# A change to a kernel

A Trainium2 kernel in raw Bass. Each change is traced through the code before it is run; then its result is given, and at the end why.

## The inputs

From the reference program:

~~~python
D_MODEL = 1024
BATCH = 1
SEQ = 256
DEPTH = 1
DEC_BATCH = 8
DEC_SEQ = 4
PAST_LEN = 1024
PAGE_SIZE = 128
MIX_W = D_MODEL
POOL_W = MIX_W // 2
POOL_WINDOWS = (2, 4, 8, 16)
N_POOL_GROUPS = 4
POOL_GW = POOL_W // N_POOL_GROUPS
POOL_STATE = 15
ATT_W = MIX_W - POOL_W
HEAD_DIM = 128
N_HEADS = ATT_W // HEAD_DIM
IDX_HEADS = 8
IDX_DIM = 64
TOPK_MAX = 256
ROPE_THETA = 10000.0
Q_BLOCK = 128
N_KEYS = 128
N_EXPERTS = N_KEYS * N_KEYS
PEER_HEADS = 8
PEER_TOPK = 16
PEER_QDIM = 256
PEER_HALF = PEER_QDIM // 2
PEER_BLOCK = 128
EPS = 1e-6
SPLIT_SIZES = (POOL_W, N_HEADS * HEAD_DIM, HEAD_DIM, HEAD_DIM, IDX_HEADS * IDX_DIM, IDX_DIM, IDX_HEADS)
IN_W = POOL_W + N_HEADS * HEAD_DIM + 2 * HEAD_DIM + IDX_HEADS * IDX_DIM + IDX_DIM + IDX_HEADS
kernel_name = "hybrid_pool_dsa_peer_step"
_drawn_inputs = setup_inputs
def setup_inputs(seed: int = 0) -> dict:
    key = jax.random.key(seed)
    ks = jax.random.split(key, 24)
    f32 = jnp.float32
    n_pages = PAST_LEN // PAGE_SIZE
    n_used = DEC_BATCH * n_pages
    n_pool = (n_used * 5 + 3) // 4
    nrm = lambda k, shape, s: jax.random.normal(k, shape, f32) * s
    perm = jax.random.permutation(ks[0], n_pool)[:n_used]
    return {
        "x_prompt": nrm(ks[1], (BATCH, SEQ, D_MODEL), 1.0),
        "x_sample": nrm(ks[2], (DEC_BATCH, DEC_SEQ, D_MODEL), 1.0),
        "cache_k": nrm(ks[3], (DEPTH, n_pool, PAGE_SIZE, HEAD_DIM), 1.0),
        "cache_v": nrm(ks[4], (DEPTH, n_pool, PAGE_SIZE, HEAD_DIM), 1.0),
        "cache_ik": nrm(ks[5], (DEPTH, n_pool, PAGE_SIZE, IDX_DIM), 1.0),
        "state_pool": nrm(ks[6], (DEPTH, DEC_BATCH, POOL_STATE, POOL_W), 1.0),
        "page_table": perm.reshape(DEC_BATCH, n_pages).astype(jnp.int32),
        "norm1_g": 1.0 + nrm(ks[7], (DEPTH, D_MODEL), 0.02),
        "w_in": nrm(ks[8], (DEPTH, D_MODEL, IN_W), D_MODEL ** -0.5),
        "q_norm_g": 1.0 + nrm(ks[9], (DEPTH, HEAD_DIM), 0.02),
        "k_norm_g": 1.0 + nrm(ks[10], (DEPTH, HEAD_DIM), 0.02),
        "w_pool": nrm(ks[11], (DEPTH, N_POOL_GROUPS, POOL_GW, POOL_GW), POOL_GW ** -0.5),
        "pool_scale": 1.0 + nrm(ks[12], (DEPTH, POOL_W), 0.1),
        "w_o": nrm(ks[13], (DEPTH, MIX_W, D_MODEL), MIX_W ** -0.5),
        "norm2_g": 1.0 + nrm(ks[14], (DEPTH, D_MODEL), 0.02),
        "w_pq": nrm(ks[15], (DEPTH, D_MODEL, PEER_HEADS * PEER_QDIM), D_MODEL ** -0.5),
        "sub_keys": nrm(ks[16], (DEPTH, PEER_HEADS, 2, N_KEYS, PEER_HALF), PEER_HALF ** -0.5),
        "expert_u": nrm(ks[17], (DEPTH, N_EXPERTS, D_MODEL), D_MODEL ** -0.5),
        "expert_v": nrm(ks[18], (DEPTH, N_EXPERTS, D_MODEL), 0.35),
    }
def setup_inputs(seed=0):
    import zlib
    import numpy as np
    out = dict(_drawn_inputs(seed))
    spreads = {}
    factors = {'q_norm_g': 5.968, 'norm2_g': 2.8}
    for name, (base, spread) in spreads.items():
        noise = np.random.default_rng([zlib.crc32(name.encode()), seed]).standard_normal(out[name].shape)
        drawn = base * np.exp(spread * noise) if base else spread * noise
        out[name] = __import__('jax').numpy.asarray(drawn.astype(out[name].dtype))
    for name, factor in factors.items():
        out[name] = (out[name] * factor).astype(out[name].dtype)
    return out
~~~

## The kernel

This version passes the check below. Parts that the changes do not touch are left out, as marked.

~~~python
from contextlib import ExitStack
import numpy as np
import concourse.bass as bass
from concourse import mybir
ALU = mybir.AluOpType
ACT = mybir.ActivationFunctionType
AX = mybir.AxisListType.X
F32 = mybir.dt.float32
F32R = mybir.dt.float32r
BF16 = mybir.dt.bfloat16
I32 = mybir.dt.int32
U32 = mybir.dt.uint32
P = 128
BANK = 512
EPS = 1e-6
THETA = 10000.0
NEG = -1e30
TAKEN = -3e38
WINDOWS = (2, 4, 8, 16)
def shape_constants(SEQ, DB, DS, PAST, NH, HD, IH, ID, NST):
    NT = SEQ + DB * DS
    pos = np.concatenate([np.arange(SEQ), np.tile(PAST + np.arange(DS), DB)]).astype(np.float32)
    tabs = []
    for dim in (HD, ID):
        half = dim // 2
        inv = (np.float32(THETA) ** (-np.arange(half, dtype=np.float32) / np.float32(half))).astype(np.float32)
        ang = pos[:, None] * inv[None, :]
        tabs += [np.cos(ang), np.sin(ang)]
    rope = np.concatenate(tabs, axis=1).astype(np.float32)
    NW = len(WINDOWS)
    band = np.zeros((SEQ, NW, SEQ), np.float32)
    band_state = np.zeros((DB * NST, NW, DB * DS), np.float32)
    band_new = np.zeros((DB * DS, NW, DB * DS), np.float32)
    for g, w in enumerate(WINDOWS):
        for t in range(SEQ):
            lo = max(0, t + 1 - w)
            band[lo:t + 1, g, t] = 1.0 / min(t + 1, w)
            band[t, g, t] -= 1.0
        for b in range(DB):
            for s in range(DS):
                for r in range(NST + s + 1 - w, NST + s + 1):
                    if r < NST:
                        band_state[b * NST + r, g, b * DS + s] = 1.0 / w
                    else:
# ... lines 45 to 51 stand in the diff
        for j in range(4):
            for h in range(IH):
                for s in range(DS):
# ... lines 55 to 60 stand in the diff
class Named(dict):
    def __init__(self, nc, ctx):
# ... lines 63 to 66 left out
def hybrid_kernel(nc, x_t, cache_kt, cache_v, cache_ikt, state_pool, page_table, gain_cols, head_gains,
# ... lines 68 to 71 left out
    DB, NPG = page_table.shape
    SEQ = k_prompt.shape[2]
    DS = k_sample.shape[2]
    D = x_t.shape[0] * x_t.shape[1]
    HD, PAGE = cache_kt.shape[2:]
    ID = cache_ikt.shape[2]
    NPOOL = cache_kt.shape[1]
    PAST = NPG * PAGE
    NST, PW = state_pool.shape[2:]
    NG = w_pool.shape[1]
    NH = (D - PW) // HD
    NK = keys_t.shape[2]
    RH = keys_t.shape[1] // 2
    IN_W = 4 * w_in_blocks.shape[3]
    ZQ = IN_W // 4
    IH = (IN_W - PW - NH * HD - 2 * HD - ID) // (ID + 1)
    TK = 16
    KC = D // P
    NS = DB * DS
    NT = SEQ + NS
    TILES = ((0, P), (P, P), (SEQ, NS))
    KEYS = PAST + DS
    KSEL_P = min(256, SEQ // 4)
    KSEL_S = min(256, KEYS // 4)
    SC = float(HD) ** -0.5
    RSLOTS = 2 * RH
# ... lines 98 to 106 left out
    psum = ctx.enter_context(nc.psum_tensor("psum", [P, 8, BANK], F32))
# ... lines 108 to 110 left out
    def at(name, off, shape, dt=F32):
        n = int(np.prod(shape[1:])) * (2 if dt == BF16 else 4)
        assert off * 4 + n <= WORDS * 4, (name, off, n, WORDS)
        high[0] = max(high[0], off * 4 + n)
        return nc.alloc_sbuf_tensor_at(name, shape, dt, offset=base + off * 4)
    cur = [0]
    def take(name, shape, dt=F32):
        n = (int(np.prod(shape[1:])) * (2 if dt == BF16 else 4) + 31) // 32 * 8
        t = at(name, cur[0], shape, dt)
        cur[0] += n
        return t
# ... lines 122 to 124 left out
    NU = NK
# ... lines 126 to 128 left out
    small = take("small", [P, 64])
# ... lines 130 to 144 left out
    cur[0] = W0
# ... lines 146 to 162 left out
    cur[0] = W0 + DB * NPG * HD
# ... lines 164 to 176 left out
    assert cur[0] <= Z0
    cur[0] = Z0
    z = take("z", [P, 3, IN_W])
    keysT = take("keysT", [P, RSLOTS, NK])
    A1 = cur[0]
    iqT = at("iqT", A1, [P, IH // 2, SEQ])
    ikT_p = at("ikT_p", A1 + IH // 2 * SEQ, [P, SEQ])
    sq2 = at("sq2", A1, [P, KC, NT])
# ... lines 185 to 188 left out
    assert cur[0] <= F0 + NK * NT
    cur[0] = F0 + NK * NT
    hT = at("hT", cur[0], [P, KC, NT])
# ... lines 192 to 209 stand in the diff
    rstd_b = take("rstd_b", [P, NT])
    ik_new = take("ik_new", [64, NS])
    w_fold = take("w_fold", [P, 2, NS])
    pnew = take("pnew", [P, 2, NS])
    assert cur[0] <= F0 + NK * NT + 10 * D
    cur[0] = F0 + NK * NT + 10 * D
# ... lines 216 to 221 left out
    assert cur[0] <= F0 + NK * NT + 10 * D + 2 * KC * NT
    cur[0] = F0 + NK * NT + 10 * D + 2 * KC * NT
# ... lines 224 to 230 stand in the diff
    cur[0] = T0
    cand = take("cand", [P, 2, 2, TK, TK])
    slots = take("slots", [P, 3, 3, RH, TK])
    picked = take("picked", [P, RH * TK, TK])
    assert cur[0] <= W0 + DB * NPG * HD
    hit = take("hit", [P, RH * TK, TK], BF16)
    cur[0] = Z0 + 2 * RSLOTS * NK
    sv = take("sv", [P, 3, RSLOTS, TK])
    fv = take("fv", [P, 3, RH, TK])
    q_rows = take("q_rows", [P, 2, P])
    assert cur[0] <= Z0 + 3 * IN_W
    cur[0] = D0
    si = take("si", [P, 3, RSLOTS, TK], U32)
    fi = take("fi", [P, 3, RH, TK], U32)
    q_tr = at("q_tr", F0 + 28 * SEQ, [P, 4, P])
    assert cur[0] <= F0 + NK * NT
    cur[0] = F0
# ... lines 248 to 269 left out
    cur[0] = H0
# ... lines 271 to 283 left out
    S = Named(nc, ctx)
# ... lines 285 to 357 left out
    def rs_copy(act, copy, q4):
        act.wait_ge(S["rs_psum"], 4 * q4 + 4)
        for t in range(2):
            a = copy(sr[:, t, 4 * q4:4 * q4 + 4, :].rearrange("p a b -> p (a b)"), psum[:, 4 + t, :])
        a.then_inc(S["rs_copied"], 1)
    with nc.Block() as block:
# ... lines 364 to 485 left out
        def _(pe):
# ... lines 487 to 512 left out
            for k in range(KC):
                pe.wait_ge(S["hT_ready"], k + 1)
                pe.wait_ge(S[f"w_in_in{k}"], 32)
                for j in range(4):
                    mm = pe.matmul(psum[32 * j:32 * j + 32, 0, 0:ZQ], hT[:, k, SEQ:NT],
                                   w_cols(j, k), start=(k == 0), stop=(k == KC - 1),
                                   tile_position=(0, 32 * j), skip_group_check=True)
# ... lines 520 to 527 left out
            def scores_s(g, q, keys, new, banks):
                for lo, w, bank in ((0, BANK, banks[0]), (BANK, BANK, banks[1]), (PAST, DS, banks[2])):
                    for j in range(4):
                        k = new(4 * g + j) if lo == PAST else keys(4 * g + j)[:, lo:lo + w]
                        mm = pe.matmul(psum[32 * j:32 * j + 32, bank, 0:w],
                                       q[:, 4 * g + j].rearrange("p h s -> p (h s)"), k, start=True, stop=True,
                                       skip_group_check=True, tile_position=(0, 32 * j))
                return mm
            z_prompt(2)
            pe.wait_ge(S["rstd_half"], 1)
# ... lines 538 to 557 left out
            for g in range(2):
                if g:
                    pe.wait_ge(S["idx_s_relu"], 1)
                scores_s(g, iq_s, lambda b: ikT[:, b, :], lambda b: ik_new[:, b * DS:(b + 1) * DS],
                         (0, 1, 2)).then_inc(S["idx_g_done"], 1)
                if g == 0:
# ... lines 564 to 573 stand in the diff
                n = P
                pe.wait_ge(S["rope_done"], t + 2)
# ... lines 576 to 584 left out
            pe.wait_ge(S["score_s_copied"], 1)
            prompt_heads(0)
            z_prompt(6)
            def prompt_idx(t):
# ... lines 589 to 591 left out
                for h in range(IH // 2):
                    for half in range(2):
                        rows = slice(ID * half, ID * (half + 1))
# ... lines 595 to 707 left out
            def rq(r, first=0, last=KC):
                if first == 0:
                    slice_in(KC + r)
                    if r == 1:
                        pe.wait_ge(S["log_s_copied"], 1)
                    if r >= 2:
                        pe.wait_ge(S["rq_copied"], r - 1)
                for k in range(first, last):
                    if r == 0:
                        pe.wait_ge(S["h2_ready"], k + 1)
                    mm = pe.matmul(psum[:, r % 2, 0:SEQ], w_slice[:, (KC + r) % SLICES, k, :], h2[:, k, 0:SEQ],
                                   start=(k == 0), stop=(k == KC - 1))
                if last == KC:
                    mm.then_inc(S["rq_psum"], 1)
            def rs(r):
                pe.wait_ge(S["rq_copied"], r + 1)
                if r == 0:
                    pe.wait_ge(S["keys_in"], 16)
                    pe.wait_ge(S["log_s_copied"], 2)
                q4 = r // 4
                if r % 4 == 0 and r >= 4:
                    pe.wait_ge(S["rs_copied"], q4)
                for t in range(2):
                    mm = pe.matmul(psum[:, 4 + t, (r % 4) * NK:(r % 4 + 1) * NK], q_ring[:, r % 2, t * P:(t + 1) * P],
                                   keysT[:, r, :], start=True, stop=True)
# ... lines 733 to 742 stand in the diff
                if g:
                    pe.wait_ge(S["sT_copied"], 1)
                for n in range(NPG):
                    tr(psum[:, 2 + n // 4, (n % 4) * P:(n % 4 + 1) * P], log_s[:, g, n * P:(n + 1) * P])
                tr(psum[0:NS, 6 + g, P:2 * P], pnew[:, g, :]).then_inc(S["sT_psum"], 1)
            def sample_values(g):
                pe.wait_ge(S["v_in"], 16 * DB * NPG)
                pe.wait_ge(S["sT_copied"], g + 1)
                for n in range(-1, NPG):
                    for j in range(4):
                        rows = slice(32 * j, 32 * j + 32)
                        a, b = ((pnewT[:, g, rows], z[0:NS, 2, O_V:O_V + HD]) if n < 0 else
                                ((probT_s, probT)[g][:, n, rows], v_cache[:, 4 * g + j, n, :]))
                        mm = pe.matmul(psum[rows, 6 + g, 0:HD], a, b, start=(n < 0), stop=(n == NPG - 1),
                                       tile_position=(0, 32 * j), skip_group_check=True)
                mm.then_inc(S["ys_psum"], 1)
            def sample_heads():
                for g in range(2):
                    pe.wait_ge(S["ys_rows_copied"], g + 1)
                    tr(psum[:, 2 + g, 0:P], ys_rows[:, g, :]).then_inc(S["ysT_psum"], 1)
            def sample_wo():
                pe.wait_ge(S["w_o_in"], 16 * KC)
                pe.wait_ge(S["ys_copied"], 2)
                for k in range(KC):
                    for j in range(4):
                        mm = pe.matmul(psum[32 * j:32 * j + 32, 6, 0:2 * P], catT[:, k, SEQ:NT],
                                       w_o_sb[:, 4 * (k // 4) + j, :, k % 4, :], start=(k == 0), stop=(k == KC - 1),
                                       tile_position=(0, 32 * j), skip_group_check=True)
                mm.then_inc(S["wo_s_psum"], 1)
            def sample_wo_t():
                pe.wait_ge(S["wo_rows_copied"], 1)
                for a in range(2):
                    mm = tr(psum[:, 7, a * P:(a + 1) * P], wo_rows[:, a, :])
                mm.then_inc(S["wo_sT_psum"], 1)
            def sample_ssq():
                pe.wait_ge(S["sq_summed"], 2)
                pe.matmul(psum[:, 2, 0:NS], ones[:, :], rstd_b[:, SEQ:NT], start=True, stop=True
                          ).then_inc(S["ssq_done"], 1)
# ... lines 781 to 813 stand in the diff
                for j in range(4):
                    slice_in(KC + RSLOTS + 4 * i + j)
                if i:
                    pe.wait_ge(S["rq_s_copied"], i)
                for k in range(KC):
                    for j in range(4):
                        mm = pe.matmul(psum[32 * j:32 * j + 32, 6, 0:P], h2[:, k, SEQ:NT], w_slice[:, j, k, :],
                                       start=(k == 0), stop=(k == KC - 1), tile_position=(0, 32 * j),
                                       skip_group_check=True)
# ... lines 823 to 828 left out
            def rs_s():
                pe.wait_ge(S["q_tr_copied"], 4)
                for j in range(4):
                    for i in range(4):
                        mm = pe.matmul(psum[32 * i:32 * i + 32, 0, j * NK:(j + 1) * NK],
                                       q_tr[:, i, 32 * j:32 * j + 32], keysT[:, 4 * i + j, :], start=True, stop=True,
                                       skip_group_check=True, tile_position=(0, 32 * i))
# ... lines 836 to 954 left out
        def _(act):
            def copy(out, in_):
                return act.activation(out, in_, ACT.Copy)
# ... lines 958 to 960 left out
            act.wait_ge(S["rstd_half"], 1)
            act.activation(rstd_a[:, 0:12], rstd_b[:, 0:12], ACT.Sqrt).then_inc(S["rstd_root"], 1)
            act.wait_ge(S["gains_in"], 16 * len(gain_loads))
            ik_loads(act, W_IK[0] + W_IK[1], W_IK[2])
            def head_root(i, n):
                act.wait_ge(S["head_var"], i + 1)
                act.activation(small[0:n, 16:16 + NH + 1], small[0:n, 8:8 + NH + 1], ACT.Sqrt
                               ).then_inc(S["head_root"], 1)
            def copy_z(i):
                t, j = UNITS[i]
                act.wait_ge(S["rstd_root"], 1)
                act.wait_ge(S["zp_done"], i + 1)
                act.activation(z[:, t, ZQ * j:ZQ * (j + 1)], psum[:, 4 + (i + 1) % 4, 0:ZQ], ACT.Copy,
# ... lines 974 to 981 stand in the diff
                copy(iqT[:, :, cols], psum[:, 2, :].rearrange("p (h t) -> p h t", h=IH // 2))
# ... lines 983 to 1001 left out
            copy(w_fold[:].rearrange("p a b -> p (a b)"), psum[:, 2, 0:2 * NS]).then_inc(S["w_fold_copied"], 1)
            head_root(1, P)
            relu_s(0)
# ... lines 1005 to 1012 stand in the diff
            copy_z(6)
            def idx_relu(t):
                act.wait_ge(S["idx_psum"], t + 1)
                out = (rel_p0, rel_p1)[t][:].rearrange("p h k -> p (h k)")
                rows = (psum[:, 5:7, :], psum[:, 0:4, :])[t].rearrange("p a b -> p (a b)")
                act.activation(out, rows, ACT.Relu).then_inc(S["idx_relu"], 1)
# ... lines 1019 to 1025 left out
            def prompt_exp(t):
# ... lines 1027 to 1030 left out
                for h in range(NH):
                    src = psum[:, 2, h * K:(h + 1) * K] if t == 0 else psum[:, h // 2, (h % 2) * K:(h % 2 + 1) * K]
                    a = act.activation(prob_p[:, h, 0:K], src,
                                       ACT.Exp, bias=small[:, 28 + 24 * t + h:29 + 24 * t + h], scale=SC,
                                       accum_out=small[:, 32 + 24 * t + h:33 + 24 * t + h])
                a.then_inc(S["p_exp"], 1)
            def copy_pT(t):
# ... lines 1038 to 1040 left out
                lo = 1 - t
                copy(probT[:, NH * lo:2 * NH, :].rearrange("p a b -> p (a b)"),
                     psum[:, 2 + lo:4, :].rearrange("p a b -> p (a b)")).then_inc(S["pT_copied"], 1)
# ... lines 1044 to 1057 left out
            for i, c in enumerate(CHUNKS):
                act.wait_ge(S["x1_prompt"], i + 1)
                act.activation(sq2[:, c, 0:SEQ], xT[:, c, 0:SEQ], ACT.Square).then_inc(S["sq2_ready"], 1)
            act.wait_ge(S["rstd_half"], 2)
# ... lines 1062 to 1067 stand in the diff
            def split_w(s, q, n, free=True):
                act.wait_ge(w_in_ring[s], 16 * q)
# ... lines 1070 to 1072 left out
            def copy_q(r):
                act.wait_ge(S["rq_psum"], r + 1)
                if r >= 2:
                    act.wait_ge(S["rs_psum"], r - 1)
                copy(q_ring[:, r % 2, :], psum[:, r % 2, 0:SEQ]).then_inc(S["rq_copied"], 1)
            def sample_exp(g):
                act.wait_ge(S["s_max"], g + 1)
                act.activation(log_s[:, g, :], log_s[:, g, :], ACT.Exp, bias=small[:, 42 + g:43 + g], scale=SC,
                               accum_out=small[:, 44 + g:45 + g]).then_inc(S["s_exp"], 1)
# ... lines 1082 to 1088 left out
            copy_q(0)
            copy_q(1)
# ... lines 1091 to 1116 stand in the diff
                copy(catT[:, NG:NG + NH, c0:c0 + 4 * DS].rearrange("p h (j s) -> p h j s", j=4),
                     psum[:, 2 + g, 0:P].rearrange("p (j h s) -> p h j s", j=4, s=DS)[:, 0:NH]
                     ).then_inc(S["ys_copied"], 1)
            act.wait_ge(S["wo_s_psum"], 1)
# ... lines 1121 to 1130 stand in the diff
            split_w(2, 1, 2, False)
            def split_v(v):
# ... lines 1133 to 1143 left out
            def hot_i(k):
                act.wait_ge(S["i_high_ready"], k + 1)
                for b in range(NB):
                    t = NB * k + b
                    a = act.activation(i_pair[:, k % 2, b, 1, :], i_pair[:, k % 2, b, 0, :].bitcast(F32), ACT.Copy,
                                       scale=w_ratio[:, t:t + 1])
                a.then_inc(S["i_low_ready"], 1)
            def weighing(k):
                n, s = G_AT + k, k % RING
                done = weighed(k)
# ... lines 1154 to 1203 left out
            act.activation(small[:, 63:64], gains[:, 0:1], ACT.Gelu)
# ... lines 1205 to 1207 left out
            for t in range(2):
                act.wait_ge(S["slots_psum"], t + 1)
# ... lines 1210 to 1219 stand in the diff
                for s in range(RING):
# ... lines 1221 to 1229 left out
            for s in range(RING):
                gated(NU // RING - 1, s, ends=True)
# ... lines 1232 to 1241 left out
            for i, (t, h) in enumerate(Y_ORDER):
                if h == 1:
                    act.wait_ge(S["y_psum"], i + 1)
                    copy(y_out[:, t, BANK * h:BANK * (h + 1)], y_bank(i)).then_inc(S["y_copied"], 1)
        @block.gpsimd
        def _(pool):
            steps = [0]
            def settle(ins):
                steps[0] += 1
                ins.then_inc(S["pool_step"], 1)
                pool.wait_ge(S["pool_step"], steps[0])
            pool.memset(ones[:, :], 1.0).then_inc(S["ones_set"], 1)
# ... lines 1254 to 1260 left out
            for i, t in enumerate(ORDER):
# ... lines 1262 to 1272 left out
                pool.tensor_tensor(tmp[0], x[:, :, 0], cos, ALU.mult)
                pool.tensor_tensor(tmp[1], x[:, :, 1], sin, ALU.mult)
                pool.tensor_tensor(tmp[2], x[:, :, 1], cos, ALU.mult)
                settle(pool.tensor_tensor(tmp[3], x[:, :, 0], sin, ALU.mult))
                pool.tensor_tensor(x[:, :, 0], tmp[0], tmp[1], ALU.subtract)
                pool.tensor_tensor(x[:, :, 1], tmp[2], tmp[3], ALU.add)
                pool.tensor_scalar(iw[0:n, t, :], z[0:n, t, O_IW:IN_W], float(IH) ** -0.5, None, ALU.mult
                                   ).then_inc(S["idx_rope_done"], 1)
                if i == 0:
# ... lines 1282 to 1288 stand in the diff
                page_loads(pool, first, cache_kt, kT[:].rearrange("p b k -> p (b k)"), PAGE, S["k_in_pool"], n)
            pool.wait_ge(S["zp_done"], 6)
            pool.wait_ge(S["idx_rope_done"], 3)
            pool.wait_ge(S["ident_in"], 16)
            pool.tensor_tensor(diag0[:], bc(ident[:], 1, IH), bc(iw[:, 0, :], 2, P), ALU.mult
                               ).then_inc(S["diag_ready"], 1)
            pool.tensor_tensor(diag1[:], bc(ident[:], 1, IH), bc(iw[:, 1, :], 2, P), ALU.mult
# ... lines 1296 to 1307 left out
            pool.tensor_tensor(h_split[:, :, 1, :], h2[:, :, 0:SEQ], h_split[:, :, 0, :].bitcast(F32),
                               ALU.subtract).then_inc(S["h_lo_p"], 1)
# ... lines 1310 to 1344 left out
        def _(dve):
            steps = [0]
            def settle(ins):
                steps[0] += 1
                ins.then_inc(S["dve_step"], 1)
                dve.wait_ge(S["dve_step"], steps[0])
# ... lines 1351 to 1365 left out
            dve.tensor_tensor(sq[:, 0, :], sq[:, 0, :], sq[:, 4, :], ALU.add).then_inc(S["sq_summed"], 1)
            dve.wait_ge(S["ssq_done"], 1)
            inverse_mean(rstd_b[:, 0:12], psum[:, 4, 0:12], D, S["rstd_half"])
            def rope_qk(i):
# ... lines 1370 to 1391 left out
                dve.tensor_tensor(x[:, :, 1], tmp[2], tmp[3], ALU.add).then_inc(S["rope_done"], 1)
            def take_top(score, work, rounds):
                best = top8[0:score.shape[0], :]
                for r in rounds:
                    left = score if r == 0 else work
                    settle(dve.max(best, left))
                    settle(dve.match_replace(work, best, left, TAKEN))
            dve.wait_ge(S["rstd_root"], 1)
            dve.wait_ge(S["z_s_done"], 1)
            for j in range(4):
                rows = slice(32 * j, 32 * j + 32)
                ins = dve.tensor_scalar(z[0:NS, 2, ZQ * j:ZQ * (j + 1)], psum[rows, 0, 0:ZQ], rstd_a[rows, 8:9], None,
                                        ALU.mult)
            ins.then_inc(S["z_s_copied"], 1)
            rope_qk(0)
            rope_qk(1)
            def max_p(t):
                dve.wait_ge(S["log_p_psum"], t + 1)
                rows = (psum[:, 2, :].rearrange("p (h k) -> p h k", h=NH) if t == 0 else
                        psum[:, 0:2, :].rearrange("p a (h k) -> p (a h) k", h=2))
                settle(dve.tensor_reduce(small[:, 24 + 24 * t:28 + 24 * t], rows, AX, ALU.max))
                dve.tensor_scalar(small[:, 28 + 24 * t:32 + 24 * t], small[:, 24 + 24 * t:28 + 24 * t], -SC, None, ALU.mult).then_inc(S["p_max"], 1)
            def select_p(t):
                K = SPAN[t]
                score, work = score_p[:, 0:K], work_p[:, 0:K]
                dve.wait_ge(S["idx_summed"], t + 1)
                dve.wait_ge(S["late_in"], 16 * len(late_loads))
                dve.tensor_tensor(score, psum[:, 7 - 7 * t, 0:K], causal[:, t, 0:K], ALU.add
                                  ).then_inc(S["score_p_ready"], 1)
                dve.wait_ge(S["score_p_ready"], t + 1)
                if t:
                    take_top(score, work, range(3))
                    max_p(0)
                    take_top(score, work, range(3, KSEL_P // 8))
                else:
                    take_top(score, work, range(KSEL_P // 8))
                settle(dve.tensor_tensor(work, work, score, ALU.is_equal))
                dve.scalar_tensor_tensor(bias_p[:, t, 0:K], work, NEG, causal[:, t, 0:K], ALU.mult, ALU.add
                                         ).then_inc(S["bias_p_ready"], 1)
            def norm_p(t):
                dve.wait_ge(S["p_exp"], t + 1)
                settle(dve.reciprocal(small[:, 36 + 24 * t:40 + 24 * t], small[:, 32 + 24 * t:36 + 24 * t]))
                K = SPAN[t]
                dve.tensor_tensor(prob_p[:, :, 0:K], prob_p[:, :, 0:K], bc(small[:, 36 + 24 * t:40 + 24 * t], 2, K), ALU.mult
                                  ).then_inc(S["p_norm"], 1)
            def add_wo(i):
                c = CHUNKS[i]
# ... lines 1439 to 1451 stand in the diff
            def h2_p(_):
                dve.wait_ge(S["rstd_root"], 2)
# ... lines 1454 to 1471 stand in the diff
                                  psum[:, 2:4, :].rearrange("p a b -> p (a b)"), ALU.add)
                settle(dve.tensor_tensor(log_s[:, g, PAST:KEYS], log_s[:, g, PAST:KEYS], psum[:, 6 + g, 0:DS],
                                         ALU.add))
                settle(dve.tensor_reduce(small[:, 40 + g:41 + g], log_s[:, g, :], AX, ALU.max))
                dve.tensor_scalar(small[:, 42 + g:43 + g], small[:, 40 + g:41 + g], -SC, None, ALU.mult
                                  ).then_inc(S["s_max"], 1)
            for g in range(2):
                dve.wait_ge(S["s_exp"], g + 1)
                settle(dve.reciprocal(small[:, 46 + g:47 + g], small[:, 44 + g:45 + g]))
                settle(dve.tensor_scalar(log_s[:, g, :], log_s[:, g, :], small[:, 46 + g:47 + g], None, ALU.mult))
                dve.tensor_tensor(pnew[:, g, :].rearrange("p (b s) -> p b s", b=DB), bc(own[:, g, :], 2, DS),
                                  bc(log_s[:, g, PAST:KEYS], 1, DB), ALU.mult).then_inc(S["pnew_ready"], 1)
            dve.wait_ge(S["wo_sT_psum"], 1)
            x_s = xT[:, :, SEQ:NT].rearrange("p (b a g) t -> p a b g t", a=2, g=2)
            for a in range(2):
                ins = dve.tensor_tensor(x_s[:, a], x_s[:, a], psum[:, 7, a * P:(a + 1) * P].rearrange(
                    "p (g b t) -> p b g t", g=2, b=2), ALU.add)
            ins.then_inc(S["x1_ready"], 1)
            dve.wait_ge(S["sq2_ready"], KC + 1)
            dve.tensor_reduce(rstd_b[:, SEQ:NT], sq2[:, :, SEQ:NT].rearrange("p c t -> p t c"), AX, ALU.add
                              ).then_inc(S["sq_summed"], 1)
            dve.wait_ge(S["ssq_done"], 3)
            inverse_mean(rstd_b[:, SEQ:NT], psum[:, 2, 0:NS], D, S["rstd_half"])
            dve.wait_ge(S["rstd_root"], 3)
# ... lines 1496 to 1498 left out
            def best16(tiles, values, places, left, sources):
                items = [(t, i) for t in tiles for i in range(len(sources[t]))]
                for t, i in items:
                    ins = dve.max(values[t][i][:, 0:8], sources[t][i])
                settle(ins)
                for t, i in items:
                    dve.max_index(places[t][i][:, 0:8], values[t][i][:, 0:8], sources[t][i])
                    ins = dve.match_replace(left[t][i], values[t][i][:, 0:8], sources[t][i], TAKEN)
                settle(ins)
                for t, i in items:
                    ins = dve.max(values[t][i][:, 8:16], left[t][i])
                settle(ins)
                for t, i in items:
                    ins = dve.max_index(places[t][i][:, 8:16], values[t][i][:, 8:16], left[t][i])
                settle(ins)
            def route(tiles, h0, blocks):
# ... lines 1515 to 1519 left out
                for t in tiles:
                    for i, h in enumerate(two):
                        ins = dve.tensor_tensor(cand[:, slot[t], i], bc(sv[:, t, 2 * h], 2, TK),
# ... lines 1523 to 1582 left out
            def hots(k):
# ... lines 1584 to 1589 left out
                ins.then_inc(S["i_high_ready"], 1)
# ... lines 1591 to 1597 left out
            def gate(s, n, steps, done=SEQ):
# ... lines 1599 to 1601 left out
                dve.tensor_tensor(row, psum[:, 2 + s, 0:done], row, ALU.mult).then_inc(S["act_free"], 1)
            def weigh(k):
# ... lines 1604 to 1612 left out
                dve.tensor_tensor(g[:, 0:n], g[:, 0:n], low[:, 0:n], ALU.add).then_inc(S["dve_step"], 1)
                dve.tensor_tensor(part[:, n:NU], g[:, n:NU], low[:, n:NU], ALU.add)
                dve.wait_ge(S["dve_step"], steps[0])
                dve.tensor_tensor(part[:, 0:n], g[:, 0:n], part[:, 0:n], ALU.mult).then_inc(S["g_done"], 1)
            def dot(u):
# ... lines 1618 to 1620 left out
                dve.scalar_tensor_tensor(rows_in[:, u % 2, :], rows_in[:, u % 2, :], 1.0, h_wide[:, :],
                                         ALU.mult, ALU.mult, accum_out=dots[:, u:u + 1]).then_inc(S["dots_done"], 1)
            def sum_row(u):
# ... lines 1624 to 1632 left out
                ins.then_inc(S["rows_summed"], 1)
            def low_w(n):
# ... lines 1635 to 1637 left out
                dve.tensor_tensor(lo, raw, w_hi[:, s].bitcast(F32), ALU.subtract).then_inc(S["w_lo_dve"], 1)
# ... lines 1639 to 1678 left out
            for i, (t, h) in enumerate(Y_ORDER):
                if h == 0:
                    dve.wait_ge(S["y_psum"], i + 1)
                    dve.tensor_copy(y_out[:, t, BANK * h:BANK * (h + 1)], y_bank(i)).then_inc(S["y_added"], 1)
    ctx.close()
_INS = ["cache_v", "state_pool", "page_table", "w_pool", "expert_u", "expert_v"]
def kernel(**inputs):
# ... lines 1686 to 1689 left out
    SEQ, D = inputs["x_prompt"].shape[1:]
    DB, DS, _ = inputs["x_sample"].shape
    _, _, PAGE, HD = inputs["cache_k"].shape
    ID = inputs["cache_ik"].shape[3]
    NST, PW = a["state_pool"].shape[2:]
    NH = (D - PW) // HD
    IH = (inputs["w_in"].shape[2] - PW - NH * HD - 2 * HD - ID) // (ID + 1)
    PAST = a["page_table"].shape[1] * PAGE
    KC = D // P
# ... lines 1699 to 1732 left out
~~~

## The check

Each version is built for the chip and then run in the instruction-level simulator with its race detector on. The run must end, and the outputs must be finite and agree with the reference within bounds. A version can fail by a data race, a semaphore race, a deadlock, NaN or inf, wrong values, a read of memory that it has not written, or a refusal by the build. The simulator fills memory that was never written with NaN and refuses most reads of bytes that still belong to an earlier tile.

## Change 1, to the kernel above

~~~diff
--- before.py
+++ after.py
@@ -45,7 +45,8 @@
                         band_new[b * DS + r - NST, g, b * DS + s] = 1.0 / w
                 band_new[b * DS + s, g, b * DS + s] -= 1.0
     causal = np.where(np.arange(SEQ)[None, :] <= np.arange(SEQ)[:, None], 0.0, NEG).astype(np.float32)
-    causal_new = np.where(np.arange(DS)[None, :] <= (np.arange(DB * DS) % DS)[:, None], 0.0, NEG).astype(np.float32)
+    causal_new = np.where(np.arange(DS)[:, None] <= (np.arange(DB * DS) % DS)[None, :], 0.0, NEG
+                          ).astype(np.float32).reshape(P, 1)
     fold = np.zeros((DB * DS, DB // 4, P), np.float32)
     own = np.zeros((P, DB // 4, DB), np.float32)
     for g in range(DB // 4):
@@ -55,6 +56,7 @@
                     row = 32 * j + h * DS + s
                     fold[(4 * g + j) * DS + s, g, row] = 1.0
                     own[row, g, 4 * g + j] = 1.0
+    fold = np.tile(fold, (P // (DB * DS), 1, 1))
     iota = np.tile(np.arange(P, dtype=np.float32)[None], (P, 1))
     return dict(c_rope=rope, c_band=band, c_band_state=band_state, c_band_new=band_new, c_causal=causal,
                 c_causal_new=causal_new, c_fold=fold, c_own=own, c_ident=np.eye(P, dtype=np.float32), c_iota=iota)
@@ -192,18 +194,29 @@
     catT = take("catT", [P, KC, NT])
     sq = at("sq", cur[0], [P, KC, NT])
     log_s = at("log_s", cur[0], [P, 2, KEYS])
-    rel_s = take("rel_s", [P, 2, KEYS])
-    bias_s = at("bias_s", cur[0], [NS, KEYS], BF16)
-    score_s = take("score_s", [NS, KEYS])
-    work_s = take("work_s", [NS, KEYS])
+    QK = PAST // 4
+    QW = QK + 1
+    SEL = cur[0]
+    rel_s = take("rel_s", [P, 2, 4, QW])
+    score4 = at("score4", SEL, [P, QW])
+    work4 = at("work4", SEL + 264, [P, QW])
+    sorted4 = at("sorted4", SEL + 528, [P, QK])
+    other2 = at("other2", SEL + 784, [2 * NS, QK])
+    pairs2 = [at(f"pairs2_{i}", SEL + 1040 + 256 * i, [2 * NS, QK]) for i in range(2)]
+    above4 = at("above4", SEL + 528, [P, QW])
+    equal4 = at("equal4", SEL + 792, [P, QW])
+    rank4 = at("rank4", SEL + 1056, [P, QK])
+    cur[0] += 2064
     qkT = take("qkT", [P, NH + 1, NT])
-    fold16 = take("fold16", [NS, 2, P], BF16)
+    fold16 = take("fold16", [P, 2, P], BF16)
+    bias4 = take("bias4", [P, QW], BF16)
+    mark4 = take("mark4", [P, 16])
     assert cur[0] <= F0 + NK * NT + 8 * D
     cur[0] = F0 + NK * NT + 8 * D
     q_s = take("q_s", [P, DB, 8, DS])
     iq_s = take("iq_s", [64, DB, IH, DS])
     q_ring = at("q_ring", cur[0], [P, 2, SEQ])
-    fold = take("fold", [NS, 2, P])
+    fold = take("fold", [P, 2, P])
     fold_iw = take("fold_iw", [NS, 2, P])
     pnewT = take("pnewT", [NS, 2, P])
     rstd_a = take("rstd_a", [P, NT])
@@ -224,7 +237,7 @@
     pages = take("pages", [1, DB * NPG], I32)
     iw = take("iw", [P, 3, IH])
     own = take("own", [P, 2, DB])
-    causal_new = take("causal_new", [NS, DS])
+    causal_new = take("causal_new", [P, 1])
     ones = take("ones", [P, P])
     sr = at("sr", Z0, [P, 2, RSLOTS, NK])
     T0 = F0 + 44 * SEQ
@@ -564,10 +577,10 @@
                     z_prompt(4, KC // 2)
             z_prompt(5, 0, 2)
             pe.wait_ge(S["idx_s_relu"], 2)
-            for lo, w, bank in ((0, BANK, 0), (BANK, BANK, 1), (PAST, DS, 2)):
-                for g in range(2):
-                    mm = pe.matmul(psum[0:NS, bank, 0:w], w_fold[:, g, :], rel_s[:, g, lo:lo + w],
-                                   start=(g == 0), stop=(g == 1))
+            for g in range(2):
+                for c in range(4):
+                    mm = pe.matmul(psum[32 * c:32 * c + 32, 0, 0:QW], w_fold[:, g, :], rel_s[:, g, c, :],
+                                   start=(g == 0), stop=(g == 1), skip_group_check=True, tile_position=(0, 32 * c))
             mm.then_inc(S["score_s_psum"], 1)
             z_prompt(5, 2)
             def prompt_heads(t):
@@ -733,10 +746,15 @@
                 mm.then_inc(S["rs_psum"], 1)
             def sample_spread(g):
                 pe.wait_ge(S["bias_s_ready"], 1)
+                pe.wait_ge(S["log_s_copied"], 2)
                 if g:
                     pe.wait_ge(S["s_max"], 1)
-                for lo, w, bank in ((0, BANK, 2), (BANK, BANK, 3), (PAST, DS, 6 + g)):
-                    mm = pe.matmul(psum[:, bank, 0:w], fold16[:, g, :], bias_s[:, lo:lo + w], start=True, stop=True)
+                for w0, w in ((0, QK), (QK, 1)):
+                    for c in range(4):
+                        rows = slice(32 * c, 32 * c + 32)
+                        out = psum[:, 2 + c // 2, (c % 2) * QK:(c % 2 + 1) * QK] if w > 1 else psum[:, 6 + g, c:c + 1]
+                        mm = pe.matmul(out, fold16[rows, g, :], bias4[rows, w0:w0 + w], start=True, stop=True,
+                                       skip_group_check=True, tile_position=(32 * c, 0))
                 mm.then_inc(S["spread_psum"], 1)
             def sample_probs(g):
                 pe.wait_ge(S["pnew_ready"], g + 1)
@@ -781,33 +799,40 @@
             sample_logits(0)
             sample_logits(1)
             rq(0)
-            for r in range(1, 11):
+            rq(1)
+            rs(0)
+            sample_spread(0)
+            rq(2)
+            rs(1)
+            sample_spread(1)
+            for r in range(3, 7):
                 rq(r)
                 rs(r - 1)
-            sample_spread(0)
+            sample_probs(0)
+            rq(7, 0, 4)
+            sample_probs(1)
+            rq(7, 4)
+            rs(6)
+            rq(8)
+            rs(7)
+            sample_values(0)
+            sample_values(1)
+            rq(9)
+            rs(8)
+            sample_heads()
+            rq(10, 0, 2)
+            sample_wo()
+            rq(10, 2, 4)
+            sample_wo_t()
+            rq(10, 4)
+            rs(9)
             rq(11)
             rs(10)
-            sample_spread(1)
-            rq(12)
-            rs(11)
-            sample_probs(0)
-            rq(13, 0, 4)
-            sample_probs(1)
-            sample_values(0)
-            sample_values(1)
-            rq(13, 4)
-            rs(12)
-            sample_heads()
-            rq(14, 0, 2)
-            sample_wo()
-            rq(14, 2, 4)
-            sample_wo_t()
-            rq(14, 4)
-            rs(13)
             sample_ssq()
-            rq(15)
-            rs(14)
-            rs(15)
+            for r in range(12, RSLOTS):
+                rq(r)
+                rs(r - 1)
+            rs(RSLOTS - 1)
             def rq_s(i):
                 if i == 0:
                     pe.wait_ge(S["h2_s_ready"], 1)
@@ -974,8 +999,9 @@
                                scale=rstd_a[:, 4 * t:4 * t + 1]).then_inc(S["zp_copied"], 1)
             def relu_s(g):
                 act.wait_ge(S["idx_g_done"], g + 1)
-                act.activation(rel_s[:, g, 0:PAST], psum[:, 0:2, :].rearrange("p a b -> p (a b)"), ACT.Relu)
-                act.activation(rel_s[:, g, PAST:KEYS], psum[:, 2, 0:DS], ACT.Relu).then_inc(S["idx_s_relu"], 1)
+                act.activation(rel_s[:, g, :, 0:QK], psum[:, 0:2, :].rearrange("p a (b k) -> p (a b) k", k=QK), ACT.Relu)
+                act.activation(rel_s[:, g, :, QK:QW], psum[:, 2, 0:DS].unsqueeze(2), ACT.Relu
+                               ).then_inc(S["idx_s_relu"], 1)
             def copy_heads(t):
                 act.wait_ge(S["heads_psum"], t + 1)
                 cols = slice(t * P, (t + 1) * P)
@@ -1005,8 +1031,7 @@
             copy_z(4)
             relu_s(1)
             act.wait_ge(S["score_s_psum"], 1)
-            copy(score_s[:, 0:PAST], psum[0:NS, 0:2, :].rearrange("p a b -> p (a b)"))
-            copy(score_s[:, PAST:KEYS], psum[0:NS, 2, 0:DS]).then_inc(S["score_s_copied"], 1)
+            copy(score4[:, :], psum[:, 0, 0:QW]).then_inc(S["score_s_copied"], 1)
             copy_z(5)
             copy_heads(0)
             head_root(2, P)
@@ -1062,6 +1087,7 @@
             act.activation(rstd_a[:, 0:SEQ], rstd_b[:, 0:SEQ], ACT.Sqrt).then_inc(S["rstd_root"], 1)
             def copy_log(g):
                 act.wait_ge(S["log_g_done"], g + 1)
+                act.wait_ge(S["bias_s_ready"], 1)
                 big, few = ((2, 1), (6, 5))[g]
                 copy(log_s[:, g, 0:PAST], psum[:, big:big + 2, :].rearrange("p a b -> p (a b)"))
                 copy(log_s[:, g, PAST:KEYS], psum[:, few, 0:DS]).then_inc(S["log_s_copied"], 1)
@@ -1091,26 +1117,23 @@
             act.wait_ge(S["h2_ready"], KC)
             copy(h_split[:, :, 0, :], h2[:, :, 0:SEQ]).then_inc(S["h_hi_p"], 1)
             copy_q(2)
+            sample_exp(0)
             copy_q(3)
+            sample_exp(1)
             copy_q(4)
             act.wait_ge(S["rows_out"], 16 * (9 + 1 + DB))
             rs_copy(act, copy, 0)
-            for r in range(5, 9):
+            for r in range(5, 7):
                 copy_q(r)
-            rs_copy(act, copy, 1)
-            for r in range(9, 11):
-                copy_q(r)
-            sample_exp(0)
-            copy_q(11)
-            sample_exp(1)
-            copy_q(12)
-            rs_copy(act, copy, 2)
             copy_sT(0)
             copy_sT(1)
+            copy_q(7)
+            copy_q(8)
+            rs_copy(act, copy, 1)
             for g in range(2):
                 act.wait_ge(S["ys_psum"], g + 1)
                 copy(ys_rows[:, g, :], psum[:, 6 + g, 0:HD]).then_inc(S["ys_rows_copied"], 1)
-            copy_q(13)
+            copy_q(9)
             for g in range(2):
                 act.wait_ge(S["ysT_psum"], g + 1)
                 c0 = SEQ + g * 4 * DS
@@ -1121,10 +1144,15 @@
             copy(wo_rows[:].rearrange("p a b -> p (a b)"), psum[:, 6, 0:2 * P]).then_inc(S["wo_rows_copied"], 1)
             act.wait_ge(S["x1_ready"], 1)
             act.activation(sq2[:, :, SEQ:NT], xT[:, :, SEQ:NT], ACT.Square).then_inc(S["sq2_ready"], 1)
+            copy_q(10)
+            copy_q(11)
+            act.wait_ge(S["rstd_half"], 3)
+            act.activation(rstd_a[:, SEQ:NT], rstd_b[:, SEQ:NT], ACT.Sqrt).then_inc(S["rstd_root"], 1)
+            copy_q(12)
+            rs_copy(act, copy, 2)
+            copy_q(13)
             copy_q(14)
             split_w(0, 1, 0, False)
-            act.wait_ge(S["rstd_half"], 3)
-            act.activation(rstd_a[:, SEQ:NT], rstd_b[:, SEQ:NT], ACT.Sqrt).then_inc(S["rstd_root"], 1)
             copy_q(15)
             split_w(1, 1, 1, False)
             rs_copy(act, copy, 3)
@@ -1210,10 +1238,10 @@
                 for i, dst in enumerate((iT, jT, wT)):
                     a = copy(dst[:, t * P:(t + 1) * P], psum[:, SLOT_BANKS[t], i * P:(i + 1) * P])
                 a.then_inc(S["slots_copied"], 1)
-            hot_i(0)
             with act.Fori(SLOTS_AT // RING, G_AT // RING) as m:
                 for s in range(RING):
                     ahead(m, s)
+            hot_i(0)
             for k in range(G_STEPS):
                 weighing(k)
             with act.Fori(G_END // RING, NU // RING - 1) as m:
@@ -1282,7 +1310,7 @@
                     pool.wait_ge(S["idx_rope_done"], 1)
                     for g in range(2):
                         pool.tensor_tensor(fold_iw[:, g, :].rearrange("t (j h s) -> t j h s", j=4, s=DS),
-                                           fold[:, g, :].rearrange("t (j h s) -> t j h s", j=4, s=DS),
+                                           fold[0:NS, g, :].rearrange("t (j h s) -> t j h s", j=4, s=DS),
                                            iw[0:NS, 2, :].unsqueeze(1).unsqueeze(3).to_broadcast([NS, 4, IH, DS]),
                                            ALU.mult).then_inc(S["fold_iw_ready"], 1)
             def k_loads(first, n):
@@ -1439,13 +1467,13 @@
                 dve.wait_ge(S["wo_psum"], i + 1)
                 dve.tensor_tensor(xT[:, c, 0:SEQ], xT[:, c, 0:SEQ], psum[:, 4 + c // 2, (c % 2) * SEQ:(c % 2 + 1) * SEQ],
                                   ALU.add).then_inc(S["x1_prompt"], 1)
-            dve.tensor_copy(fold16[:], fold[:])
+            dve.tensor_scalar(fold16[:], fold[:], -NEG, None, ALU.mult)
             dve.tensor_copy(iota16[:, :], iota[:, :]).then_inc(S["iota16_ready"], 1)
             dve.wait_ge(S["ident_in"], 16)
             dve.tensor_reduce(fold4[:, :], ident[:].rearrange("p (j t) -> p t j", t=NS), AX, ALU.add
                               ).then_inc(S["fold4_ready"], 1)
             dve.wait_ge(S["score_s_copied"], 1)
-            settle(dve.tensor_tensor(score_s[:, PAST:KEYS], score_s[:, PAST:KEYS], causal_new[:, :], ALU.add))
+            settle(dve.tensor_tensor(score4[:, QK:QW], score4[:, QK:QW], causal_new[:, :], ALU.add))
             def norm2_p(_):
                 dve.wait_ge(S["ssq_done"], 2)
                 inverse_mean(rstd_b[:, 0:SEQ], psum[:, 0, 0:SEQ], D, S["rstd_half"])
@@ -1454,18 +1482,97 @@
                 for c in range(KC):
                     dve.scalar_tensor_tensor(h2[:, c, 0:SEQ], xT[:, c, 0:SEQ], gains[:, KC + c:KC + c + 1],
                                              rstd_a[:, 0:SEQ], ALU.mult, ALU.mult).then_inc(S["h2_ready"], 1)
-            between = {1: ((rope_qk, 2),),
-                       4: ((select_p, 0),), 5: ((select_p, 1),), 6: ((norm_p, 0),),
-                       7: ((max_p, 1),), 8: ((norm_p, 1),), 17: ((norm2_p, 0), (h2_p, 0))}
-            between.update({13 + i: ((add_wo, 2 * i), (add_wo, 2 * i + 1)) for i in range(KC // 2)})
-            for r in range(KSEL_S // 8):
-                for step, which in between.get(r, ()):
-                    step(which)
-                take_top(score_s[:, :], work_s[:, :], [r])
-            settle(dve.tensor_tensor(work_s[:, :], work_s[:, :], score_s[:, :], ALU.is_equal))
-            dve.tensor_scalar(bias_s[:, 0:PAST], work_s[:, 0:PAST], NEG, None, ALU.mult)
-            dve.scalar_tensor_tensor(bias_s[:, PAST:KEYS], work_s[:, PAST:KEYS], NEG, causal_new[:, :], ALU.mult,
-                                     ALU.add).then_inc(S["bias_s_ready"], 1)
+            ROUNDS = KSEL_S // 8
+            quads = [slice(NS * c, NS * c + NS) for c in range(4)]
+            first2 = sorted4[0:2 * NS, :]
+            limit4, counts4, room4 = mark4[:, 0:1], mark4[:, 1:4], mark4[:, 4:6]
+            flat = small[0:NS, 32:56]
+            most, spare = flat[:, 0:1], flat[:, 1:2]
+            tallies = small[0:NS, 40:52].rearrange("p (k c) -> p k c", c=4)
+            room = small[0:NS, 52:60].rearrange("p (k c) -> p k c", c=4)
+            every = ones[:, 0:1].to_broadcast([P, QK])
+            def rounds(n):
+                for _ in range(n):
+                    r = done[0]
+                    left = score4[:, :] if r == 0 else work4[:, :]
+                    best = sorted4[:, 8 * r:8 * r + 8]
+                    settle(dve.max(best, left))
+                    if r < ROUNDS - 1:
+                        settle(dve.match_replace(work4[:, :], best, left, TAKEN))
+                    done[0] += 1
+            def join(_):
+                dve.tensor_copy(other2[quads[0], :], sorted4[quads[1], :])
+                settle(dve.tensor_copy(other2[quads[1], :], sorted4[quads[3], :]))
+                settle(dve.tensor_copy(sorted4[quads[1], :], sorted4[quads[2], :]))
+                settle(dve.tensor_tensor(pairs2[0][:, :], first2, other2[:, ::-1], ALU.max))
+            def order(stage):
+                a, b = (pairs2[(stage + i) % 2][:, :].rearrange("p (n h d) -> p n h d", h=2, d=QK >> (stage + 1))
+                        for i in range(2))
+                dve.tensor_tensor(b[:, :, 0], a[:, :, 0], a[:, :, 1], ALU.max)
+                settle(dve.tensor_tensor(b[:, :, 1], a[:, :, 0], a[:, :, 1], ALU.min))
+            def cut(_):
+                ends = pairs2[STAGES % 2]
+                settle(dve.tensor_copy(other2[quads[0], :], ends[quads[1], :]))
+                settle(dve.tensor_tensor(first2[quads[0], :], ends[quads[0], :], other2[quads[0], ::-1], ALU.max))
+                settle(dve.tensor_reduce(most, first2[quads[0], :], AX, ALU.min))
+                for q in quads:
+                    ins = dve.tensor_copy(limit4[q, :], most)
+                settle(ins)
+            def tally(_):
+                dve.scalar_tensor_tensor(above4[:, 0:QK], score4[:, 0:QK], limit4, every, ALU.is_gt, ALU.mult,
+                                         accum_out=counts4[:, 0:1])
+                dve.scalar_tensor_tensor(equal4[:, 0:QK], score4[:, 0:QK], limit4, every, ALU.is_equal, ALU.mult,
+                                         accum_out=counts4[:, 1:2])
+                dve.tensor_scalar(above4[:, QK:QW], score4[:, QK:QW], limit4, None, ALU.is_gt)
+                settle(dve.tensor_scalar(counts4[:, 2:3], score4[:, QK:QW], limit4, None, ALU.is_equal))
+                settle(dve.tensor_tensor(counts4[:, 0:1], counts4[:, 0:1], above4[:, QK:QW], ALU.add))
+                for c, q in enumerate(quads):
+                    ins = dve.tensor_copy(tallies[:, :, c], counts4[q, :])
+                settle(ins)
+                dve.tensor_tensor_scan(rank4[:, :], equal4[:, 0:QK], equal4[:, 0:QK], 0.0, ALU.add, ALU.max)
+                settle(dve.tensor_reduce(spare, tallies[:, 0, :], AX, ALU.add))
+            def admit(_):
+                ties = tallies[:, 1:3, :].rearrange("p k c -> p (k c)")
+                held = room.rearrange("p k c -> p (k c)")
+                settle(dve.tensor_scalar(spare, spare, -1.0, float(KSEL_S), ALU.mult, ALU.add))
+                settle(dve.tensor_tensor_scan(held, ties, ties, 0.0, ALU.add, ALU.max))
+                settle(dve.scalar_tensor_tensor(held, ties, spare, held, ALU.add, ALU.subtract))
+                for c, q in enumerate(quads):
+                    ins = dve.tensor_copy(room4[q, :], room[:, :, c])
+                settle(ins)
+                dve.scalar_tensor_tensor(equal4[:, 0:QK], rank4[:, :], room4[:, 0:1], equal4[:, 0:QK], ALU.is_le, ALU.mult)
+                settle(dve.scalar_tensor_tensor(equal4[:, QK:QW], room4[:, 1:2], 1.0, counts4[:, 2:3], ALU.is_ge, ALU.mult))
+                dve.scalar_tensor_tensor(bias4[:, :], above4[:, :], 1.0, equal4[:, :], ALU.subtract, ALU.add
+                                         ).then_inc(S["bias_s_ready"], 1)
+            done = [0]
+            STAGES = 8
+            assert QK == 1 << STAGES and ROUNDS * 8 == KSEL_S == QK
+            rounds(6)
+            rope_qk(2)
+            rounds(5)
+            select_p(0)
+            rounds(3)
+            select_p(1)
+            norm_p(0)
+            rounds(2)
+            max_p(1)
+            rounds(2)
+            norm_p(1)
+            rounds(ROUNDS - done[0])
+            add_wo(0)
+            join(0)
+            for i in range(1, 5):
+                add_wo(i)
+                order(2 * i - 2)
+                order(2 * i - 1)
+            add_wo(5)
+            cut(0)
+            add_wo(6)
+            tally(0)
+            add_wo(7)
+            admit(0)
+            norm2_p(0)
+            h2_p(0)
             for g in range(2):
                 dve.wait_ge(S["spread_psum"], g + 1)
                 dve.tensor_tensor(log_s[:, g, 0:PAST], log_s[:, g, 0:PAST],
~~~

### Trace

1. The hunks in order.
- Host: `causal_new` becomes [128,1] and `fold` is tiled to 128 rows.
- SBUF: `score4`, `work4`, `sorted4`, `other2`, `pairs2`, `above4`, `equal4` and `rank4` lie over `rel_s`; `fold16`, `bias4`, `mark4` and `causal_new` get 128 partitions.
- PE: the sample score goes to bank 0 by column tiles; `sample_spread` uses four row tiles into banks 2, 3 and 6+g; the rq/rs/sample order changes.
- Act: `relu_s`, the score copy, a `bias_s_ready` wait in `copy_log`, the copy order, and `hot_i(0)` after a loop.
- Pool: `fold[0:NS]`.
- DVE: quarter sorts, merge, threshold, tie admission.

2. Space. QK=256, QW=257. In words from F0+NK*NT: `catT` 2304 (`hT` uses `at` and adds nothing), `rel_s` 2056, the gap 2064, `qkT` 1440, `fold16` 128, `bias4` (514+31)//32*8=136, `mark4` 16. The sum is 8144 against 8192, 192 bytes spare. The temporaries end at SEL+1552, inside `rel_s`. `fold` keeps its per-partition size, and `causal_new` still rounds up to 8 words in `take`.

3. Constants. `causal_new` is [4,32] reshaped, so row 32c+t holds key c against t%4. That agrees with `rel_s[:, g, :, QK:QW]` taking psum column c into quarter c. The tiled fold gives each row group the same 32×128 map. The load lines are left out; a whole-tile load fits the new shapes.

4. Score. `psum[32 * c:32 * c + 32, 0, 0:QW]` runs g=0 with start, then g=1, per c. The Trainium skill's PSUM page makes the zero region bank × quadrant, so c=1's start leaves c=0's sum alone. 257 columns fit a bank. Bank 0 is free after `idx_s_relu` 2. Act copies after `score_s_psum`, when PE has finished reading `rel_s`, so writing `score4` over it is ordered. DVE writes `work4` only after `score_s_copied`, which carries the same order.

5. Sort. `rounds` totals 6+5+3+2+2=18, then 14, making 32; r=0 reads `score4`, r=17 and r=31 read `work4`, and each `max` and replace is settled. `sorted4` holds the best 256 of 257 descending. No quarter can supply more than 256 winners, so nothing needed is lost.

6. Merge. `join` puts quarters 1 and 3 into `other2`, settles, then moves quarter 2 over quarter 1. The maximum against the reversed list is bitonic. `order(0)` has d=128, `order(4)` d=8, `order(7)` d=1; eight stages end in `pairs2[0]`, which is what `cut` reads. The minimum of the last merge is the 256th largest of 1028. Paired DVE inputs begin in quadrant 0, while single-input copies do the shifts, so the two-quadrant hang condition does not arise.

7. Are overlays read late? `above4` covers 528–784, over `sorted4` and the first word of `other2`; `equal4` and `rank4` cover most of the rest of `other2` and parts of `pairs2[0]` and `pairs2[1]`. All those reads precede settled instructions in `cut`. `score4` at 0–256 is untouched until `copy_log`.

8. Counts. `accum_out` writes `counts4[:, 0:1]`; the settled `tensor_scalar` comes before the add. `ones` is set before PE's first ssq matmul, and DVE has waited on `ssq_done`. `tallies` occupy small columns 40–51, `room` 52–59, `most` 32 and `spare` 33. Act's `prompt_exp` used 52–59, but `norm_p(1)` waited for it first. `sample_exp` uses 42–45 only after `s_max`, which is later on DVE.

9. Ties. `held` is an inclusive prefix over old quarters and then new keys; `(ties + spare) - held` is the room left. `rank4 <= room4` admits the earliest ties. `(above - 1) + equal` gives 0 or -1, and `fold16` scaled by 1e30 spreads -1e30. Masked new keys sit far below the threshold because 1024 past keys exist, so the dropped explicit mask is covered.

10. Does `copy_log`'s wait form a cycle? DVE increments `bias_s_ready` in `admit`, before `norm2_p`. Act squares chunks after `x1_prompt`, then needs `rstd_half` 2, also after `admit`. `add_wo` needs prompt PE work only. No cycle, and the wait covers the `log_s` overlay, which `rstd_half` 2 already orders.

11. Spread. `sample_spread` waits `log_s_copied` 2, so banks 2, 3, 6 and 7 are evacuated; g=1 waits `s_max` 1. DVE's reads of `log_s` follow through `spread_psum`. Key quarter c lands at bank 2+c//2, half c%2, matching the flattened add; column c of bank 6+g matches new key c.

12. Row tiles. c=0 and c=1 use `tile_position=(32 * c, 0)` into bank 2 on all quadrants with no wait. The PSUM page says different row tiles must not write one bank × quadrant at once. Their columns are disjoint, PE matmuls start and complete in program order, and nothing accumulates across them. On silicon this is a genuine hazard; whether the simulator reports PE against PE here is not stated. It stays open as the chief risk.

13. Order of PE and Act. First: rq0, rq1, rs0, spread0, rq2, rs1, spread1; `copy_q(2)` needs rs_psum 1 and `sample_exp(0)` needs spread0's result, both met. Middle: `rs(4)` needs `rs_copied` 1, after `copy_q(4)` and `sample_exp(1)`, available. `sample_probs(1)` needs `copy_sT(0)`, after `copy_q(6)` with rs_psum 5, met by rs4. `rs(7)` needs `copy_q(7)` after `copy_sT(1)`, met. `rs(8)` needs `rs_copy(1)` with rs_psum 8, met by rs7. `sample_wo` needs `ys_copied` 2 after `copy_q(9)` with rs_psum 8, met. Last: act's `rstd_half` 3 follows `sample_ssq`, after rs10, which needs only `copy_q(10)`; `rs_copy(2)` needs rs11, run after rq12; rs12 needs `rs_copied` 3, met. `copy_q(15)` needs rq_psum 16 and rs_psum 14; rs13 precedes rs14. No loop.

14. Banks reused. `sample_probs` follows `pnew_ready`, after both `s_max` steps on DVE; `sample_heads` follows `ys_rows_copied`; `sample_ssq` follows the `ysT` copies through x1. `sr` covers words 0–4095 of z, while O_V in tile 2 begins at 3728+1152, outside.

15. `hot_i(0)` now follows the `ahead` loop. A cycle would need PE to wait on `i_low_ready` before finishing the matmuls of that loop. Those PE lines are left out; the act order places G after G_AT, which is consistent with no cycle.

16. Weighing. The arithmetic, overlays, space and printed waits hold. The riskiest access is the row-tile spread: disjoint columns and ordered matmul completion keep its values intact, but leave a possible bank-conflict report. A bank race ranks ahead of the unseen `hot_i` deadlock; neither is shown to be certain. The forecast is a pass.

Verdict before the run: it passes the check (chance of passing: 70 in 100).

### Result

The version failed with a data race.

~~~text
PsumBankConflict: PSUM bank conflict (core 0): PE WRITE(psum) and the earlier PE WRITE(psum) both use PSUM bank 2, partitions 0-31, and nothing orders them: the earlier instruction is PE instruction #379 and engine PE is only synchronized with PE instructions through #368. PSUM collision: two Tensor Engine matmuls from different row tiles (stationary operands at SBUF partitions 0 and 32, tiling mode 32x128) write the same PSUM bank quadrant (partitions 0-127 and 0-127) without ordering. The PE array runs different row tiles of one tiling mode concurrently; on trn2 this is NRT error 1004 (PSUM_COLLISION) at 4 or more fp32 columns per matmul and silently wrong sums at 1-2 columns.
Prior Instruction I-1894 :  PE Matmult wait:S[log_s_copied]>=2 out=[dt.float32@psum_set+1024:[[4096, 128], [1, 256]]] in=[dt.bfloat16@bias4_116_set:[[257, 32], [1, 256]], dt.bfloat16@fold16_115_set:[[256, 32], [1, 128]]] start_tensor_calc=True stop_tensor_calc=True tile_size=(32, 128) tile_position=(0, 0) 
Current Instruction I-1895 :  PE Matmult out=[dt.float32@psum_set+1280:[[4096, 128], [1, 256]]] in=[dt.bfloat16@bias4_116_set+8224:[[257, 32], [1, 256]], dt.bfloat16@fold16_115_set+8192:[[256, 32], [1, 128]]] start_tensor_calc=True stop_tensor_calc=True tile_size=(32, 128) tile_position=(32, 0) 
~~~

## Trying a fix

Step 12 found it: I-1894 and I-1895, row tiles 0 and 32, both write bank 2 unordered. Bank 3 and bank 6+g repeat the slip. A repair must supply completion waits between row tiles; counting `spread_psum` per matmul does so without new banks or names.

~~~diff
--- before.py
+++ after.py
@@ -754,7 +754,8 @@
                         rows = slice(32 * c, 32 * c + 32)
                         out = psum[:, 2 + c // 2, (c % 2) * QK:(c % 2 + 1) * QK] if w > 1 else psum[:, 6 + g, c:c + 1]
-                        mm = pe.matmul(out, fold16[rows, g, :], bias4[rows, w0:w0 + w], start=True, stop=True,
-                                       skip_group_check=True, tile_position=(32 * c, 0))
-                mm.then_inc(S["spread_psum"], 1)
+                        pe.matmul(out, fold16[rows, g, :], bias4[rows, w0:w0 + w], start=True, stop=True,
+                                  skip_group_check=True, tile_position=(32 * c, 0)
+                                  ).then_inc(S["spread_psum"], 1)
+                        pe.wait_ge(S["spread_psum"], 8 * g + 4 * (w0 // QK) + c + 1)
             def sample_probs(g):
                 pe.wait_ge(S["pnew_ready"], g + 1)
@@ -1575,5 +1576,5 @@
             h2_p(0)
             for g in range(2):
-                dve.wait_ge(S["spread_psum"], g + 1)
+                dve.wait_ge(S["spread_psum"], 8 * (g + 1))
                 dve.tensor_tensor(log_s[:, g, 0:PAST], log_s[:, g, 0:PAST],
                                   psum[:, 2:4, :].rearrange("p a b -> p (a b)"), ALU.add)
~~~

Each row tile now completes before the next starts, in banks 2, 3 and 6+g alike. PE counts 1 to 16; DVE waits for 8 and 16, and the ninth increment follows PE's own wait for 8, so no semaphore race follows. PE waits only on its own earlier matmul, so no cycle is added. The remaining risk lies behind the old failure: the reordered tail, the moved `hot_i(0)` and the final values have not yet run. Chance of passing: 84 in 100.

The patched version passed the check.

The pass confirms that the waits close the row-tile collision and that the counts 8 and 16 hold; the patched version was not run on a chip. The cause's "must supply completion waits" is too strong: one bank per row tile would also serve. The patch adds more order than needed, since going from c=1 to c=2 changes bank, and so it gives up all overlap between the row tiles.

## Why change 1 failed

The deciding rule is in the Trainium skill's PSUM page: different row tiles may not write one bank and quadrant at the same time, and disjoint columns do not help. Before the change, `fold16[:, g, :]` held a single row tile of 32 rows, so two row tiles could not meet there. A chip would meet this fault too: the page gives error 1004 at 4 or more columns and silently wrong sums at 1 to 2.

The trace in hindsight. Step 12 reached the right lines and even cited the rule, then weakened it with "PE matmuls start and complete in program order, and nothing accumulates across them" and left it open. Program order does not separate row tiles: the Trainium skill's TensorE page has tiles in distinct row groups running concurrently, starting about 4 ns apart. The check runs with a race detector and fails a data race, so doubt about the simulator was no ground for a pass.

Step 16 repeated the error by saying that disjoint columns keep the values intact. Listing the bank for c=0 to 3 (2, 2, 3, 3, then `6 + g` four times) beside the four start partitions, with no wait in the loop, decides the case.

Step 15's open question about `hot_i(0)` is answered for the simulator only: the patched version leaves that move in place and passed.

To carry over. When matmuls use different row tiles, as here by `tile_position=(32 * c, 0)`, list the PSUM bank and quadrants of each tile's output. Two different row tiles of one tiling mode that share a bank and quadrant, with nothing to order the first's completion before the second, are a collision, even with disjoint columns and in-order issue.
